# A change to a kernel

A Trainium2 kernel in raw Bass. Each change is traced through the code before it is run; then its result is given, and at the end why.

## The inputs

From the reference program:

~~~python
D_MODEL = 1024
BATCH = 1
SEQ = 512
DEPTH = 1
DEC_BATCH = 8
DEC_SEQ = 1
PAST_LEN = 2048
PAGE_SIZE = 128
D_RNN = 1280
RNN_BLOCKS = 16
RNN_BW = D_RNN // RNN_BLOCKS
CONV_W = 4
LRU_C = 8.0
N_HEADS = 16
N_KV = 4
HEAD_DIM = 64
GROUP = N_HEADS // N_KV
WINDOW = 128
ROPE_THETA = 10000.0
Q_W = N_HEADS * HEAD_DIM
KV_W = N_KV * HEAD_DIM
PEER_HEADS = 8
N_KEYS = 128
N_EXPERTS = N_KEYS * N_KEYS
PEER_DK = 256
PEER_DHALF = PEER_DK // 2
PEER_TOPK = 16
PEER_HK = PEER_HEADS * PEER_TOPK
PEER_CHUNK = 64
EPS = 1e-6
NEG = -1e30
IN_SPLITS = [D_RNN, 2 * D_RNN, 2 * D_RNN + Q_W, 2 * D_RNN + Q_W + KV_W,
             2 * D_RNN + Q_W + 2 * KV_W, 2 * D_RNN + Q_W + 2 * KV_W + D_MODEL]
D_IN = 2 * D_RNN + Q_W + 2 * KV_W + 2 * D_MODEL
kernel_name = "hybrid_rglru_swa_peer_decode_step"
~~~

The reference program's inputs, by name, type and shape:

~~~text
x_prompt: float32 [1, 512, 1024]
x_sample: float32 [8, 1, 1024]
state_conv: float32 [1, 8, 3, 1280]
state_rnn: float32 [1, 8, 1280]
cache_win_k: float32 [1, 8, 128, 4, 64]
cache_win_v: float32 [1, 8, 128, 4, 64]
c_prompt: float32 [1, 1024]
c_sample: float32 [8, 1024]
g_norm1: float32 [1, 1024]
g_norm2: float32 [1, 1024]
g_final: float32 [1024]
w_mod: float32 [1, 1024, 6144]
b_mod: float32 [1, 6144]
w_in: float32 [1, 1024, 6144]
conv_w: float32 [1, 4, 1280]
conv_b: float32 [1, 1280]
w_a: float32 [1, 16, 80, 80]
b_a: float32 [1, 1280]
w_i: float32 [1, 16, 80, 80]
b_i: float32 [1, 1280]
lam: float32 [1, 1280]
w_rnn_out: float32 [1, 1280, 1024]
sinks: float32 [1, 16]
w_attn_out: float32 [1, 1024, 1024]
w_out: float32 [1, 1024, 1024]
w_pq: float32 [1, 1024, 2048]
sub_keys: float32 [1, 8, 2, 128, 128]
u_tab: float32 [1, 16384, 1024]
v_tab: float32 [1, 16384, 1024]
~~~

## The kernel

This version passes the check below. Parts that the changes do not touch are left out, as marked.

~~~python
from contextlib import ExitStack
import concourse.bass as bass
from concourse import mybir
F32 = mybir.dt.float32
U32 = mybir.dt.uint32
ALU = mybir.AluOpType
ACT = mybir.ActivationFunctionType
AX = mybir.AxisListType
P = 128
D = 1024
SEQ = 512
NB = 8
N = SEQ + NB
DC = D // P
RNN = 1280
RC = RNN // P
# ... lines 17 to 19 left out
NH, NKV, HD = 16, 4, 64
G = NH // NKV
HH = HD // 2
KVW = NKV * HD
TILES = SEQ // P
# ... lines 25 to 27 left out
PH, NKEYS, TOPK = 8, 128, 16
NCOND = 1 + NB
# ... lines 30 to 35 left out
BAND = [list(range((P * j) // RBW * RBW // P, (-(-P * (j + 1) // RBW) * RBW - 1) // P + 1)) for j in range(RC)]
CONST_COLS = {}
# ... lines 38 to 40 left out
    CONST_COLS[_name] = (_at, _w)
    _at += _w
NCONST = _at
# ... lines 44 to 50 left out
CT = 2
CP = CT * P
W = CP + NB
TOK = (CP, W)
HALF5 = RC // 2
CW, RW = DC * W, RC * W
LOCAL_COLS = {}
# ... lines 58 to 60 left out
    LOCAL_COLS[_name] = (_at, _w)
    _at += _w
NLOCAL = _at
PIECE_COLS = {"band": 6 * P, "rnn": RC * P, "keys": 4 * P}
OWN, EXTRA = 5, 6
SLOTW = RC * P
NACC = 5
STEPS = CT * NKV
# ... lines 69 to 75 stand in the diff
        ("xr", 2): [("mod", 4)], ("xr", 4): [("modT", 4)], ("xr", 6): [("mod", 5)], ("xr", 8): [("modT", 5)],
        ("v", CT - 1): [("mod", 6)], ("band", RC - 1): [("modT", 6), ("mod", 7)], ("turn", QK_THEN[-2]): [("modT", 7)],
        "scores": [("mod", 8)], ("o", 0): [("modT", 8), ("mod", 9)], ("o", 1): [("modT", 9)],
        "norm": [("mod", 10), ("mod", 11)], "rows": [("modT", 10), ("modT", 11)]}
def _plan():
    def product(ch, name, i=0, pieces=(), cost=0.0):
        NO[ch, name, i] = len(NO)
        COST.append(cost)
        for p in pieces:
            key = (ch,) + p
            if key not in PIECE_NO:
                PIECE_NO[key] = len(PIECE_NO)
                FIRST[key] = len(NO) - 1
            LAST[key] = len(NO)
# ... lines 90 to 92 left out
    def block(ch, name, c):
        product(ch, name, c, ((name, c),), 3.6)
# ... lines 95 to 98 left out
    def chunk(ch):
# ... lines 100 to 114 left out
        for c in QK_THEN:
            block(ch, "qk", c)
            product(ch, "turn", last, (), 0.45)
            mods(ch, ("turn", last))
# ... lines 119 to 126 stand in the diff
            if i + 1 < STEPS:
                product(ch, "s", 2 * i + 2, (), 0.9)
                product(ch, "s", 2 * i + 3, (), 0.9)
            for c in GR_AT[i]:
                block(ch, "gr", c)
            product(ch, "o", i, (), 1.5)
# ... lines 133 to 144 left out
        for c in range(DC):
            block(ch, "out", c)
        product(ch, "norm", 1, (), 3.5)
        mods(ch, "norm")
        for i in range(2 * (CT + ch)):
            product(ch, "rowsx", i, (), 1.0)
        mods(ch, "rows")
# ... lines 152 to 157 stand in the diff
                product(ch, "rowsh", i, (), 1.0)
            if pair == 1:
                if ch:
                    product(ch, "spread", 0, (), 0.9)
                    product(ch, "spread", 1, (), 0.9)
                else:
                    product(1, "norm", 0, (), 3.5)
        for i in range(2):
            product(ch, "gt2", i, (), 0.9)
    mods(0, "first")
    product(0, "norm", 0, (), 3.5)
    mods(0, "second")
    for ch in range(2):
        chunk(ch)
# ... lines 172 to 178 stand in the diff
        late = int(FIRST[p] >= PEER_FROM)
        s = place[late] % (OWN if late else OWN + EXTRA)
        place[late] += 1
        slot[p], after[p] = s, last.get(s, 0)
        count[s] = count.get(s, 0) + 1
        nth[p], last[s] = count[s], LAST[p]
    return slot, nth, after
PIECE_SLOT, PIECE_NTH, PIECE_AFTER = _slots()
EXTRA_OVER = max(LAST[p] for p in PIECES if PIECE_SLOT[p] >= OWN)
HEADS = TILES * PH
GROUPS = 2 * HEADS
PARTS = 4
SAMPLE_HEAD = HEADS - PH
SAMPLE_GROUP = 2 * SAMPLE_HEAD
ORDER = list(range(TILES - 1)) + [TILES, TILES - 1]
LAST_GROUP = [2 * PH * (t + 1) - 1 for t in range(TILES - 1)] + [SAMPLE_GROUP, GROUPS]
def _group(g):
    head, part = divmod(g, 2) if g <= SAMPLE_GROUP else (SAMPLE_HEAD + 1 + (g - SAMPLE_GROUP - 1) // 2, (g - SAMPLE_GROUP - 1) % 2)
    return head, part, next(o for o, last in enumerate(LAST_GROUP) if g <= last)
# ... lines 198 to 204 stand in the diff
U_SLOTS = V_SLOTS = SLOT * (GROUPS + 1)
U_QUARTERS = U_SLOTS // 2
QUAD = 4
V_EARLY, V_LAG = 1.5, 10
DOTS_LAG, TURN_LEAD, SUMS_LAG = 2, 3, 2
WEIGHTS_LAG = PARTS + DOTS_LAG
# ... lines 211 to 239 left out
NWEIGHTS, NINDEX, NTURN = 26, 3, 3
# ... lines 241 to 245 left out
A_H = 0
# ... lines 247 to 257 left out
A_STAGE = A_TURN + 768 + 64
# ... lines 259 to 268 left out
def peer_program(nc, X, Wd, O):
    ctx = ExitStack()
    with ctx:
        def sb(name, shape, dt=F32):
            return ctx.enter_context(nc.sbuf_tensor(name, shape, dt))
        def sem(name):
            return ctx.enter_context(nc.semaphore(name))
        arena = sb("arena", [P, A_END])
        const = sb("const", [P, NLOCAL])
        par = sb("par", [P, NPAR])
        mod = sb("mod", [P, 6 * DC, NCOND])
# ... lines 280 to 286 left out
        turned = ctx.enter_context(nc.psum_tensor("turned", [P, 512], F32))
# ... lines 288 to 300 left out
        ident, ones = cst("ident"), cst("ones")
# ... lines 302 to 333 left out
        hT = area(A_H, CW, DC)
        x1 = area(A_H, CW, DC)
        squares2 = area(A_H + CW, CW, DC)
        rstd2 = area(A_QK + CW, W)
        h2T = area(A_P, CW, DC)
        pq = [area(A_PQ0, CW, DC), area(A_H, CW, DC)]
# ... lines 340 to 353 left out
        stage = [area(A_STAGE + a * 2 * NKEYS, 2 * NKEYS) for a in range(2)]
# ... lines 355 to 364 left out
        fstat = pk[:, 24:28]
        w_s = pk[:, 32:40]
        known = pk[:, 296:296 + 2 * SLOT * NWEIGHTS].rearrange("p (g t k) -> p g t k", g=NWEIGHTS, t=2)
        wcol = [known[:, i, 1, :] for i in range(NWEIGHTS)]
        keyi, posi, pos2 = pku[:, 0:32], pku[:, 32:48], pku[:, 48:80]
# ... lines 370 to 376 stand in the diff
        s_free = [sem(f"s_free{i}") for i in range(NACC)]
        s_d, s_a = sem("s_d"), sem("s_a")
        s_sig0, s_cond = sem("s_sig0"), sem("s_cond")
        s_h = sem("s_h")
        s_sq = sem("s_sq")
        s_tap, s_cv, s_conv = sem("s_tap"), sem("s_cv"), sem("s_conv")
        s_elam, s_lam = sem("s_elam"), sem("s_lam")
        s_tanh, s_decay, s_var, s_root = sem("s_tanh"), sem("s_decay"), sem("s_var"), sem("s_root")
        s_gates, s_state = sem("s_gates"), sem("s_state")
        s_kz, s_rot, s_keyz = sem("s_kz"), sem("s_rot"), sem("s_keyz")
        s_hg = sem("s_hg")
        s_sm, s_exp, s_prob = sem("s_sm"), sem("s_exp"), sem("s_prob")
        s_sv, s_smax, s_sa, s_o = sem("s_sv"), sem("s_smax"), sem("s_sa"), sem("s_o")
        s_stale = sem("s_stale")
# ... lines 391 to 397 stand in the diff
        s_sidx, s_idxread = sem("s_sidx"), sem("s_idxread")
        s_u = [sem(f"s_u{j}") for j in range(SLOT)]
        s_vt = [sem(f"s_vt{j}") for j in range(SLOT)]
        s_urd, s_vrd = sem("s_urd"), sem("s_vrd")
        s_gl, s_wcol = sem("s_gl"), sem("s_wcol")
        s_mask, s_apart, s_turned, s_vidx, s_spread, s_vidxread = [sem(n) for n in ("s_mask", "s_apart", "s_turned", "s_vidx", "s_spread", "s_vidxread")]
        s_gfin = sem("s_gfin")
        s_xin, s_xins = sem("s_xin"), sem("s_xins")
        s_yfree, s_x2, s_rms, s_fin, s_store = sem("s_yfree"), sem("s_x2"), sem("s_rms"), sem("s_fin"), sem("s_store")
        s_passed = sem("s_passed")
        def await_product(eng, ch, name, i=0):
            n = NO[ch, name, i]
            eng.wait_ge(s_ready, n + 1)
            return acc[n % NACC]
        def release(ins, ch, name, i=0):
            ins.then_inc(s_free[NO[ch, name, i] % NACC], 1)
        def await_read(eng, ch, name, i=0):
            n = NO[ch, name, i]
            eng.wait_ge(s_free[n % NACC], n // NACC + 1)
        def await_piece(eng, p):
            s = PIECE_SLOT[p]
            eng.wait_ge(s_w[s], 16 * PIECE_NTH[p])
            return ring[s]
# ... lines 421 to 429 left out
        for ch in range(2):
# ... lines 431 to 447 left out
        block = ctx.enter_context(nc.Block())
        @block.sync
        def _(sp):
# ... lines 451 to 453 left out
            def load(p):
                name, i = p[1], p[2]
                if PIECE_AFTER[p]:
                    sp.wait_ge(s_ready, PIECE_AFTER[p])
# ... lines 458 to 473 left out
            def load_until(p):
                while loaded[0] <= PIECE_NO[p]:
                    load(order[loaded[0]])
                    loaded[0] += 1
            def store_spill(ch, name, i, dst, rows=P):
# ... lines 479 to 481 left out
                await_read(sp, ch, name, i)
                sp.dma_start(dst, spill[k % NSPILL][0:rows, :]).then_inc(s_sp[k % NSPILL], 16)
            def dense():
                sp.dma_start(small[:, 0:DC * NCOND], X["cT"]).then_inc(s_c, 16)
                load_until((0, "mod", 3))
# ... lines 487 to 497 stand in the diff
                for ch in range(2):
                    yield from load_while(NO[ch, "s", 0])
                    if ch == 0:
                        sp.dma_start(O["win_k"], X["keep_k"]).then_inc(s_st, 16)
                        sp.dma_start(O["win_v"], X["keep_v"]).then_inc(s_st, 16)
                    else:
                        yield NO[ch, "s", 0]
                        await_read(sp, ch, "v", 1)
                        sp.dma_start(O["v"], v_row[:, v_slot(1, 1), :]).then_inc(s_st, 16)
                        await_read(sp, ch, "v", CT)
                        sp.dma_start(O["vs"], v_row[0:NB, 3, :]).then_inc(s_st, 16)
                        sp.wait_ge(s_rot, RC + 2)
                        sp.dma_start(O["kT"], qk[:, 2 * G:2 * G + 2, CP - P:W]).then_inc(s_st, 16)
# ... lines 511 to 515 left out
                        sp.dma_start(area(A_CACHE, 2048), X["caches"][:, 0:2048]).then_inc(s_kc, 16)
# ... lines 517 to 519 left out
                        sp.dma_start(area(A_CACHE, 2048), X["caches"][:, 2048:4096]).then_inc(s_vc, 16)
# ... lines 521 to 524 left out
                    sp.dma_start(x1[:, :, 0:n], X["xT"].rearrange("p (c n) -> p c n", c=DC)[:, :, at:at + n]).then_inc(s_xres, 16)
# ... lines 526 to 545 left out
                            store_spill(ch, "keys", n, key_rows[tile_of(ch, t), :, cols] if t < CT else key_srows[:, cols],
                                        rows_of(t))
            def load_stage(head):
                a = head % 2
                if head >= 2:
                    sp.wait_ge(s_idx, head - 1)
                if head != SAMPLE_HEAD:
                    tile, hh = divmod(head - int(head > SAMPLE_HEAD), PH)
                    ch, t = divmod(tile, CT)
                    k = SPILL_NO[ch, "keys", (CT + ch) * (hh // 2) + t]
                    assert k < stored[0]
                    spilled(sp, k)
                    sp.dma_start(stage[a], key_rows[tile, :, hh * 256:(hh + 1) * 256]).then_inc(s_stage[a], 16)
                else:
                    for pair in range(PH // 2):
                        k = SPILL_NO[1, "keys", (CT + 1) * pair + CT]
                        assert k < stored[0]
                        spilled(sp, k)
                    sp.dma_start(stage[a][0:NB * PH, :], key_srows.rearrange("b (h k) -> (b h) k", h=PH)).then_inc(s_stage[a], 16)
            def load_xin(tile):
# ... lines 566 to 570 left out
                if tile == TILES:
                    sp.wait_ge(s_ready, NO[1, "pq", 2 * PH - 1] + 1)
# ... lines 573 to 577 left out
            def store_tile(tile):
                sp.wait_ge(s_fin, ORDER.index(tile) + 1)
                if tile == TILES:
                    sp.dma_start(O["ys"], hcur[1][0:NB, :]).then_inc(s_stores, 16)
                else:
                    sp.dma_start(O["y"][tile + 1], ysum).then_inc(s_store, 16)
            course = Course(dense())
            course.until(PEER_FROM)
            for k in range(QUARTERS + 8):
                if k == 4:
# ... lines 588 to 595 stand in the diff
                        sp.dma_start(eidx_s[e:P:2, :], eidx[SAMPLE_HEAD % NINDEX][0:PH * NB, SLOT * e:SLOT * e + SLOT]).then_inc(s_sidx, 16)
                    load_xin(TILES)
                if k == RANK_FROM[SAMPLE_HEAD] + 7:
                    sp.wait_ge(s_gs, SAMPLE_HEAD + 1)
                    for e in range(2):
                        sp.dma_start(w_s[e:P:2, :], gs[SAMPLE_HEAD % 3][0:PH * NB, SLOT * e:SLOT * e + SLOT]).then_inc(s_sw, 16)
# ... lines 602 to 609 left out
            sp.wait_ge(s_store, 16 * TILES)
# ... lines 611 to 613 left out
        def _(pe):
            issued = [0]
            def take(ch, name, i=0):
                n = NO[ch, name, i]
                assert n == issued[0], (ch, name, i)
                issued[0] += 1
                if n >= NACC:
                    pe.wait_ge(s_free[n % NACC], n // NACC)
                return acc[n % NACC]
            def project(ch, name, c, rhs, ks=DC):
                w = await_piece(pe, (ch, name, c))[:, 0:ks * P].rearrange("p (k m) -> p k m", k=ks)
                a, n = take(ch, name, c), TOK[ch]
# ... lines 626 to 631 stand in the diff
                for what, i in MODS.get(place, ()) if ch == 0 else ():
                    yield NO[0, what, i]
                    if what == "mod":
                        ws = [await_piece(pe, (0, "mod", 4 * i + q))[:, 0:D].rearrange("p (k m) -> p k m", k=DC) for q in range(4)]
                        a = take(0, "mod", i)
                        for k in range(DC):
                            for q in range(4):
                                mm = pe.matmul(a[32 * q:32 * q + 32, 0:P], cond[:, k, :], ws[q][:, k, :], start=(k == 0), stop=(k == DC - 1))
                    else:
                        a = take(0, "modT", i)
                        await_read(pe, 0, "mod", i)
                        mm = pe.transpose(a[:, 0:P], mrow[i], ident)
                    mm.then_inc(s_ready, 1)
            def square_sum(ch, which, squares):
                a, n = take(ch, "norm", which), TOK[ch]
# ... lines 647 to 654 stand in the diff
                n = TOK[ch]
                for j in range(HALF5 * b, HALF5 * b + HALF5):
                    w = await_piece(pe, (ch, "band", j))[:, 0:6 * P].rearrange("p (g i m) -> p g i m", g=2, i=3)
                    for gate in range(2):
                        yield NO[ch, "band", 2 * j + gate]
                        a = take(ch, "band", 2 * j + gate)
                        for i, k in enumerate(BAND[j]):
                            mm = pe.matmul(a[:, 0:n], w[:, gate, i, :], xc[:, k, 0:n], start=(i == 0), stop=(i == len(BAND[j]) - 1))
                        mm.then_inc(s_ready, 1)
# ... lines 664 to 669 stand in the diff
                rows = rows_of(t)
                ws = [await_piece(pe, (ch, "v", c))[:, 0:D].rearrange("p (k n) -> p k n", k=4) for c in range(2)]
                a = take(ch, "v", t)
                for k in range(DC):
                    mm = pe.matmul(a[0:rows, 0:KVW], hT[:, k, t * P:t * P + rows], ws[k // 4][:, k % 4, :],
                                   start=(k == 0), stop=(k == DC - 1))
                mm.then_inc(s_ready, 1)
            def att_scores(ch, i):
# ... lines 678 to 684 left out
                for half in range(2):
                    yield NO[ch, "s", 2 * i + half]
                    a = take(ch, "s", 2 * i + half)
                    for e in range(2):
                        j = 2 * half + e
                        mm = pe.matmul(a[:, e * 2 * P + lo:(e + 1) * 2 * P], qk[:, g // 2 * G + j, t * P:(t + 1) * P],
                                       kz[:, g, t * P + lo:(t + 2) * P], start=True, stop=True)
                    mm.then_inc(s_ready, 1)
            def att_transposes(ch, i):
                pe.wait_ge(s_prob, STEPS * ch + i + 1)
                for kb in range(0 if ch or i >= NKV else 1, 2):
                    yield NO[ch, "t", 2 * i + kb]
                    a = take(ch, "t", 2 * i + kb)
                    for j in range(G):
                        mm = pe.transpose(a[:, j * P:(j + 1) * P], probs[i % 2][:, j, kb * P:kb * P + P], ident)
                    mm.then_inc(s_ready, 1)
            def att_values(ch, i):
                t, g = divmod(i, NKV)
                first = 0 if ch or t else 1
# ... lines 704 to 706 left out
                for kb in range(first, 2):
                    slot = (tile_of(ch, t) - 1 + kb) % 3
                    mm = pe.matmul(a[:, :], v_row[:, slot, g // 2 * P:(g // 2 + 1) * P], probsT[i % 2][:, kb, :],
                                   start=(kb == first), stop=(kb == 1))
                mm.then_inc(s_ready, 1)
            def sample_product(n):
                a = take(1, "sample", n)
                if n == 0:
# ... lines 715 to 720 left out
                    mm = pe.matmul(a[:, P:P + 1], sp_prod, ones[:, 0:1], start=True, stop=True)
                elif n == 1:
                    pe.wait_ge(s_sa, 1)
                    pe.transpose(a[:, 0:P], sp_sT, ident)
                    mm = pe.matmul(a[:, 256:512], cst("sel16")[0:NB, :], v_row[0:NB, 3, :], start=True, stop=True)
                elif n == 2:
                    pe.wait_ge(s_sv, 2)
                    mm = pe.transpose(a[:, 0:P], sp_p[:, 0:P], ident)
                else:
                    pe.wait_ge(s_vc, 16)
                    await_read(pe, 1, "sample", 2)
                    for e in range(2):
# ... lines 733 to 737 left out
                        mm = pe.matmul(a[HD * e:HD * e + HD, 256:256 + NB * NH // 2], sp_v, sp_dg[:, e:P:2], start=True, stop=True)
                mm.then_inc(s_ready, 1)
            def token_rows(ch, name, src):
                for i in range(2 * (CT + ch)):
                    t, h = divmod(i, 2)
                    rows = rows_of(t)
                    yield NO[ch, name, i]
                    a = take(ch, name, i)
# ... lines 746 to 751 stand in the diff
                for c in range(4 * pair, 4 * pair + 4):
                    await_read(pe, ch, "pq", c)
                for t in range(CT + ch):
                    rows = rows_of(t)
                    yield NO[ch, "keys", (CT + ch) * pair + t]
                    a = take(ch, "keys", (CT + ch) * pair + t)
                    for c in range(4):
                        mm = pe.matmul(a[0:rows, c * P:(c + 1) * P], pq[q][:, 4 * h + c, t * P:t * P + rows], wk[:, c, :],
                                       start=True, stop=True)
                    mm.then_inc(s_ready, 1)
            def chunk(ch):
# ... lines 763 to 781 left out
                for c in QK_THEN:
                    yield NO[ch, "qk", c]
                    project(ch, "qk", c, hT)
                    turned_rows(ch, last)
                    yield from modulations(ch, ("turn", last))
                    last = c
# ... lines 788 to 795 stand in the diff
                    if i + 1 < STEPS:
                        yield from att_scores(ch, i + 1)
                    for c in GR_AT[i]:
                        yield NO[ch, "gr", c]
                        project(ch, "gr", c, hT)
# ... lines 801 to 815 left out
                for c in range(DC):
# ... lines 817 to 822 left out
                    project(ch, "attn", c, qk)
                yield NO[ch, "out", 0]
                pe.wait_ge(s_mg, DC * (ch + 1))
# ... lines 826 to 843 stand in the diff
                        yield from token_rows(ch, "rowsh", h2T)
                    if pair == 1:
                        if ch:
                            for h in range(2):
                                yield NO[1, "spread", h]
                                a = take(1, "spread", h)
                                for e in range(2):
                                    await_read(pe, 1, "rowsh", 2 * CT + e)
                                pe.matmul(a[:, :], cst("sel16")[0:NB, :], srows[0:NB, h * 512:(h + 1) * 512],
                                          start=True, stop=True).then_inc(s_ready, 1)
# ... lines 854 to 856 left out
                for h in range(2):
                    yield NO[ch, "gt2", h]
                    if ch == 0:
                        await_read(pe, 0, "modT", NMODS - 2 + h)
                    a = take(ch, "gt2", h)
                    for k in range(4):
                        gain = mod[:, 5 * DC + 4 * h + k, :]
                        if ch:
                            mm = pe.transpose(a[0:NB, k * P:(k + 1) * P], gain[:, 1:NCOND], ident)
                        else:
                            mm = pe.matmul(a[:, k * P:(k + 1) * P], gain[:, 0:1].to_broadcast([P, P]), ident, start=True, stop=True)
                    mm.then_inc(s_ready, 1)
# ... lines 869 to 876 left out
            def turn(g):
                n = TURN_NO[g]
# ... lines 879 to 884 stand in the diff
                pe.matmul(turned[:, 256:256 + SLOT], apart[n % 2][:, 0:P], to_gather, start=True, stop=True).then_inc(s_turned, 1)
            def expert_sums(g, a):
                o = GROUP[g][2]
                first = a == 0 and (g == 0 or GROUP[g - 1][2] != o)
                pe.wait_ge(s_spread, g + 1)
                if first and o:
                    pe.wait_ge(s_yfree, o)
# ... lines 892 to 894 left out
                for h in range(2):
                    for q in range(QUAD):
                        j = QUAD * a + q
                        rows = slice(32 * q, 32 * q + 32) if g != SAMPLE_GROUP else slice(0, 32)
                        mm = pe.matmul(y[rows, h, :], spread[g % NTURN][:, 32 * j:32 * j + 32], rows_v[j][:, h * 512:(h + 1) * 512],
                                       start=first and (g != SAMPLE_GROUP or q == 0), stop=True, skip_group_check=True)
                mm.then_inc(s_vrd, 1)
# ... lines 902 to 913 left out
        def _(act):
            mine = [0]
            def link(ins):
                mine[0] += 1
                ins.then_inc(s_a, 1)
                act.wait_ge(s_a, mine[0])
            eps = prm("eps")
            def take(ch, name, i=0):
                return await_product(act, ch, name, i)
            def modulations(ch, place):
                for what, i in MODS.get(place, ()) if ch == 0 else ():
                    if what == "mod":
                        yield NO[0, "mod", i]
                        a = take(0, "mod", i)
                        release(act.copy(mrow[i], a[:, 0:P]), 0, "mod", i)
            def first_norm_squares(ch):
                act.wait_ge(s_x, 16 * (ch + 1))
                n = TOK[ch]
                for c in range(DC):
                    act.activation(squares1[:, c, 0:n], xT[:, c, 0:n], ACT.Square).then_inc(s_sq, 1)
# ... lines 934 to 939 stand in the diff
                for j in range(HALF5 * b, HALF5 * b + HALF5):
                    for gate, (dst, bias) in enumerate(((gate_r, "ba"), (gate_i, "bi"))):
                        yield NO[ch, "band", 2 * j + gate]
                        a = take(ch, "band", 2 * j + gate)
                        release(act.activation(dst[:, j % HALF5, 0:n], a[:, 0:n], ACT.Sigmoid, bias=prm(bias)[:, j:j + 1]),
                                ch, "band", 2 * j + gate)
                for j in range(HALF5 * b, HALF5 * b + HALF5):
                    await_read(act, ch, "band", 2 * j)
# ... lines 948 to 953 left out
            def roots(ch, b):
                n = TOK[ch]
                for j in range(HALF5 * b, HALF5 * b + HALF5):
                    act.wait_ge(s_var, RC * ch + j + 1)
                    act.activation(root_a[:, j % HALF5, 0:n], root_a[:, j % HALF5, 0:n], ACT.Sqrt).then_inc(s_root, 1)
# ... lines 959 to 975 left out
            def gated(ch, c):
                a, n = take(ch, "gr", c), TOK[ch]
                if ch * RC + c >= 2:
                    act.wait_ge(s_hg, ch * RC + c - 1)
                release(act.activation(gelt[c % 2][:, 0:n], a[:, 0:n], ACT.Gelu), ch, "gr", c)
# ... lines 981 to 1005 left out
            def chunk(ch):
                n = TOK[ch]
                cw, cb = prm("convw", CONV), prm("convb")
                for c in range(RC):
# ... lines 1010 to 1017 left out
                    await_read(act, ch, "xr", c)
# ... lines 1019 to 1040 left out
                for i, c in enumerate(QK_THEN):
                    yield NO[ch, "qk", c]
                    query(ch, c)
                    if i == 1:
                        roots(ch, 1)
# ... lines 1046 to 1051 stand in the diff
                    yield from att_copies(ch, i)
# ... lines 1053 to 1058 stand in the diff
                    yield from modulations(ch, ("o", i))
                for c in range(DC):
                    yield NO[ch, "gate_r", c]
# ... lines 1062 to 1065 left out
                yield NO[ch, "gate_a", 0]
                merge_gate(ch, "gate_a", 0)
                for c in range(DC):
# ... lines 1069 to 1074 stand in the diff
                    act.wait_ge(s_x1, DC * ch + c + 1)
                    act.activation(squares2[:, c, 0:n], x1[:, c, 0:n], ACT.Square).then_inc(s_sq, 1)
                yield NO[ch, "norm", 1]
                root(ch, 1)
                yield from modulations(ch, "norm")
                for i in range(2 * (CT + ch)):
                    yield NO[ch, "rowsx", i]
                    spill_rows(ch, "rowsx", i, rows_of(i // 2))
                for pair in range(PH // 2):
                    for c in range(4 * pair, 4 * pair + 4):
# ... lines 1085 to 1096 stand in the diff
                        yield NO[ch, "rowsh", i]
                        a = take(ch, "rowsh", i)
                        dst = (h_later + [srows] if ch else hcur)[t][0:rows_of(t), h * 512:(h + 1) * 512]
                        release(act.copy(dst, a[0:rows_of(t), :]), ch, "rowsh", i)
# ... lines 1101 to 1110 left out
            def dense():
                act.wait_ge(s_c, 16)
                act.wait_ge(s_cond, 1)
                act.activation(cond[:, :, 0:NCOND], cT, ACT.Sigmoid).then_inc(s_sig0, 1)
                act.wait_ge(s_par, 16)
# ... lines 1116 to 1146 left out
            def turn(g):
                n = TURN_NO[g]
                if g >= NTURN:
                    act.wait_ge(s_vrd, 2 * (g - NTURN + 1))
# ... lines 1151 to 1158 left out
                    act.wait_ge(s_vidxread, n - NTURN + 1)
                act.wait_ge(s_turned, n + 1)
                act.copy(vidx[n % NTURN], turned[:, 256:256 + SLOT]).then_inc(s_vidx, 1)
# ... lines 1162 to 1167 stand in the diff
                rows = P if tile < TILES else NB
                dst = ysum if tile < TILES else hcur[1]
                act.copy(dst[0:rows, :].rearrange("p (h n) -> p h n", h=2), y[0:rows, :, :]).then_inc(s_yfree, 1)
            def root_mean_square(o):
# ... lines 1172 to 1175 left out
                act.activation(junk[0:rows, :], src[0:rows, :], ACT.Square, accum_out=fstat[0:rows, 0:1]).then_inc(s_rms, 1)
                act.wait_ge(s_rms, 2 * o + 1)
                act.activation(fstat[0:rows, 1:2], fstat[0:rows, 0:1], ACT.Sqrt, bias=eps[0:rows, :], scale=1.0 / D).then_inc(s_rms, 1)
# ... lines 1179 to 1198 left out
        def _(dve):
            mine = [0]
            ranked = [0]
            def link(ins):
                mine[0] += 1
                ins.then_inc(s_d, 1)
                dve.wait_ge(s_d, mine[0])
# ... lines 1206 to 1230 left out
            def scale_rows(ch, which, dst, src, r):
# ... lines 1232 to 1234 left out
                for c in range(DC):
                    ins = dve.tensor_tensor(dst[:, c, 0:n], src[:, c, 0:n], r[:, 0:n], ALU.mult)
                link(ins)
            def gains(shift, g):
                gain = mod[:, shift + DC:shift + 2 * DC, :]
                link(dve.scalar_tensor_tensor(gain, gain, 1.0, g.unsqueeze(2).to_broadcast([P, DC, NCOND]), ALU.add, ALU.mult))
            def modulate(ch, shift, rows, to):
                gain = mod[:, shift + DC:shift + 2 * DC, :]
# ... lines 1243 to 1261 left out
            def sample_conv():
# ... lines 1263 to 1266 left out
                dve.wait_ge(s_conv0, 16)
# ... lines 1268 to 1275 left out
            def variances(ch, b):
                n = TOK[ch]
                for j in range(HALF5 * b, HALF5 * b + HALF5):
                    dve.wait_ge(s_decay, RC * ch + j + 1)
                    i, sq = j % HALF5, gelt[j % 2][:, 0:n]
# ... lines 1281 to 1294 stand in the diff
                    link(dve.tensor_tensor(xc[:, js, CP:W], xc[:, js, CP:W], gate_i[:, :, CP:W], ALU.add))
                    dve.tensor_copy(st_h[:, js, :], xc[:, js, CP - 1:W]).then_inc(s_gates, 1)
                else:
                    dve.tensor_copy(st_h[:, js, 0:1], xc[:, js, CP - 1:CP]).then_inc(s_gates, 1)
            def rotate(ch, c):
                n = TOK[ch]
                a = await_product(dve, ch, "turn", c)
                dve.tensor_tensor(a[:, 0:n], a[:, 0:n], cst("sin")[:, 0:n], ALU.mult)
                link(dve.tensor_tensor(qk[:, c, 0:n], qk[:, c, 0:n], cst("cos")[:, 0:n], ALU.mult))
                release(dve.tensor_tensor(qk[:, c, 0:n], qk[:, c, 0:n], a[:, 0:n], ALU.add), ch, "turn", c)
                await_read(dve, ch, "turn", c)
                dve.sem_inc(s_rot, 1)
# ... lines 1307 to 1316 left out
            mask = cst("mask")
# ... lines 1318 to 1351 left out
            def gate_rows(ch, c):
                n = TOK[ch]
                await_read(dve, ch, "gr", c)
                dve.tensor_tensor(xc[:, c, 0:n], xc[:, c, 0:n], gelt[c % 2][:, 0:n], ALU.mult).then_inc(s_hg, 1)
            def sample_queries():
# ... lines 1357 to 1363 left out
                for kk in range(2):
                    ins = dve.tensor_tensor(sp_prod.rearrange("p (b k h) -> p b k h", b=NB, k=2)[:, :, kk, :],
# ... lines 1366 to 1409 left out
            def residual(ch, c):
# ... lines 1411 to 1415 left out
                await_read(dve, ch, "out", c)
                if ch:
                    dve.tensor_tensor(x1[:, c, CP:W], x1[:, c, CP:W], sgt[:, NB * c:NB * c + NB], ALU.add).then_inc(s_x1, 1)
                else:
                    dve.sem_inc(s_x1, 1)
            def chunk(ch):
                n = TOK[ch]
                if ch:
                    await_product(dve, 0, "keys", CT * PH // 2 - 1)
# ... lines 1425 to 1435 left out
                    for k in range(A_SPILLS - NSPILL, A_SPILLS):
                        spilled(dve, k)
# ... lines 1438 to 1444 stand in the diff
                    if c == 9:
                        place_keys(ch)
                yield NO[ch, "band", 2 * RC - 1]
                variances(ch, 1)
# ... lines 1449 to 1459 stand in the diff
                yield NO[ch, "turn", QK_THEN[-1]]
                rotate(ch, QK_THEN[-1])
# ... lines 1462 to 1465 left out
                for i in range(STEPS):
                    if i + 1 < STEPS:
                        yield from att_mask(ch, i + 1)
# ... lines 1469 to 1474 stand in the diff
                    yield NO[ch, "o", i]
                    att_output(ch, i)
                    yield from modulations(ch, ("o", i))
                await_read(dve, ch, "o", STEPS - 1)
# ... lines 1479 to 1514 left out
            def dense():
# ... lines 1516 to 1525 left out
                for i in range(4):
                    await_read(dve, 0, "modT", i)
# ... lines 1528 to 1531 left out
            def dot_products(g, js):
                o = GROUP[g][2]
                if js[0] == 0:
                    if g >= 2:
                        dve.wait_ge(s_wcol, g - 1)
                    if g == 0 or GROUP[g - 1][2] != o:
                        tile = ORDER[o]
                        for h in range(2):
                            if tile == TILES:
                                await_read(dve, 1, "spread", h)
                            else:
                                await_read(dve, tile // CT, "rowsh", 2 * (tile % CT) + h)
# ... lines 1544 to 1548 left out
                ranked[0] += 1
                ins.then_inc(s_top, 1)
                dve.wait_ge(s_top, ranked[0])
# ... lines 1552 to 1558 stand in the diff
                    x = stage[a][:, s * NKEYS:(s + 1) * NKEYS]
                    for r in range(2):
                        b = best[:, s, 8 * r:8 * r + 8]
# ... lines 1562 to 1597 left out
            def sieves():
                dve.wait_ge(s_const, 16)
# ... lines 1600 to 1604 left out
            def turn(g):
# ... lines 1606 to 1612 left out
            def shares(head):
# ... lines 1614 to 1617 left out
                elif head >= 3:
                    dve.wait_ge(s_wcol, FIRST_GROUP[head - 2])
                dve.tensor_scalar(gs[head % 3], fexp, frec, None, ALU.mult).then_inc(s_gs, 1)
                dve.wait_ge(s_gs, head + 1)
            def add_residual(o):
# ... lines 1623 to 1630 stand in the diff
                    dve.wait_ge(s_xins, 16)
                dve.tensor_tensor(dst[0:rows, :], dst[0:rows, :], x[0:rows, :], ALU.add).then_inc(s_x2, 1)
            def final_norm(o):
                tile = ORDER[o]
                rows = P if tile < TILES else NB
                dst = ysum if tile < TILES else hcur[1]
# ... lines 1637 to 1725 left out
def kernel(**inputs):
# ... lines 1727 to 1775 left out
    const = np.zeros((P, NCONST), np.float32)
# ... lines 1777 to 1789 left out
    turn = np.zeros((P, P))
# ... lines 1791 to 1812 left out
    sent, X, Wd, O = {}, {}, {}, {}
# ... lines 1814 to 1819 left out
    for name, shape in outs.items():
        O[name] = nc.dram_tensor(f"out_{name}", shape, F32, kind="ExternalOutput").ap()
# ... lines 1822 to 1830 left out
        rows = rows.reshape(NB, P - 1, NKV, HD)
# ... lines 1832 to 1836 left out
~~~

## The check

Each version is built for the chip and then run in the instruction-level simulator with its race detector on. The run must end, and the outputs must be finite and agree with the reference within bounds. A version can fail by a data race, a semaphore race, a deadlock, NaN or inf, wrong values, a read of memory that it has not written, or a refusal by the build. The simulator fills memory that was never written with NaN and refuses most reads of bytes that still belong to an earlier tile.

## Change 1, to the kernel above

~~~diff
--- before.py
+++ after.py
@@ -69,7 +69,8 @@
 NO, PIECE_NO, LAST, FIRST = {}, {}, {}, {}
 COST = []
 QK_FIRST, QK_THEN = (8, 9, 0, 1), (2, 3, 4, 5, 6, 7)
-GR_AT = ((0,), (1,), (2, 3), (4,), (5,), (6, 7), (8,), (9,))
+GR_EARLY = 2
+GR_AT = ((2,), (3,), (4,), (5,), (6,), (7,), (8,), (9,))
 SAMPLE_AT = {1: 0, 2: 1, 3: 2, 4: 3}
 NMODS = 6 * DC // 4
 MODS = {"first": [("mod", 0), ("mod", 1)], "second": [("mod", 2), ("mod", 3)] + [("modT", i) for i in range(4)],
@@ -119,8 +120,10 @@
             last = c
         product(ch, "turn", last, (), 0.45)
         mods(ch, "scores")
+        block(ch, "gr", 0)
         product(ch, "s", 0, (), 0.9)
         product(ch, "s", 1, (), 0.9)
+        block(ch, "gr", 1)
         for i in range(STEPS):
             for kb in range(0 if ch or i >= NKV else 1, 2):
                 product(ch, "t", 2 * i + kb, (), 1.0)
@@ -152,6 +155,8 @@
         for pair in range(PH // 2):
             for c in range(4 * pair, 4 * pair + 4):
                 block(ch, "pq", c)
+                if ch == 0 and c == 1:
+                    product(0, "first", 0, (("keys", 0),), 0.5)
             for t in range(CT + ch):
                 product(ch, "keys", (CT + ch) * pair + t, (("keys", pair),), 0.9)
             for i in range(0 if pair else 2 * (CT + ch)):
@@ -172,7 +177,7 @@
 _plan()
 PIECES = sorted(PIECE_NO, key=PIECE_NO.get)
 NPRODUCTS = len(NO)
-PEER_FROM = NO[0, "keys", 0] + 1
+PEER_FROM = NO[0, "first", 0] + 1
 def _slots():
     slot, nth, after, last, count, place = {}, {}, {}, {}, {}, [0, 0]
     for p in PIECES:
@@ -198,7 +203,8 @@
 GROUP = [_group(g) for g in range(GROUPS + 1)]
 FIRST_GROUP = [next(g for g, (head, _, _) in enumerate(GROUP) if head == h) for h in range(HEADS + 1)]
 TURN_NO = [g if g < SAMPLE_GROUP else g - 1 for g in range(GROUPS + 1)]
-RANK_FROM = [PARTS * g - 2 * PARTS for g in FIRST_GROUP]
+RANK_FROM = [PARTS * g - 2 * PARTS + 2 * int(h == 1) for h, g in enumerate(FIRST_GROUP)]
+STAGE_AT = [f + 1 if h in (1, CT * PH) else f - 1 for h, f in enumerate(RANK_FROM)]
 HALF_WAY = NO[1, "keys", 0] + 1
 HALF_QUARTER = PARTS * (2 * PH * CT - 2)
 LAST_QUARTER = HALF_QUARTER + 20
@@ -370,7 +376,7 @@
         eidx_s = pku[:, 80:88]
         eidx = [pku[:, 88 + TOPK * a:88 + TOPK * (a + 1)] for a in range(NINDEX)]
         vidx = [pku[:, 88 + TOPK * NINDEX + SLOT * a:88 + TOPK * NINDEX + SLOT * (a + 1)] for a in range(NTURN)]
-        s_c, s_par, s_x, s_const, s_conv0 = sem("s_c"), sem("s_par"), sem("s_x"), sem("s_const"), sem("s_conv0")
+        s_c, s_par, s_x, s_const, s_const2, s_conv0 = [sem(n) for n in ("s_c", "s_par", "s_x", "s_const", "s_const2", "s_conv0")]
         s_cs, s_xres, s_kc, s_vc = sem("s_cs"), sem("s_xres"), sem("s_kc"), sem("s_vc")
         s_w = [sem(f"s_w{i}") for i in range(OWN + EXTRA)]
         s_ready = sem("s_ready")
@@ -391,7 +397,6 @@
         s_mg, s_x1 = sem("s_mg"), sem("s_x1")
         s_sp = [sem(f"s_sp{i}") for i in range(NSPILL)]
         s_st = sem("s_st")
-        s_first = sem("s_first")
         s_stage = [sem(f"s_stage{i}") for i in range(2)]
         s_top, s_fv, s_fexp, s_idx, s_gs = sem("s_top"), sem("s_fv"), sem("s_fexp"), sem("s_idx"), sem("s_gs")
         s_sw, s_stores = sem("s_sw"), sem("s_stores")
@@ -487,11 +492,13 @@
                 sp.dma_start(xT[:, :, 0:CP], X["xT"].rearrange("p (c n) -> p c n", c=DC)[:, :, 0:CP]).then_inc(s_x, 16)
                 sp.dma_start(par[:, :], X["par"]).then_inc(s_par, 16)
                 a, b = CONST_COLS["ident"][0], LOCAL_COLS["ident"][0]
-                sp.dma_start(const[:, b:b + 4 * P], X["const"][:, a:a + 4 * P]).then_inc(s_const, 16)
+                sp.dma_start(const[:, b:b + 2 * P], X["const"][:, a:a + 2 * P]).then_inc(s_const, 16)
+                load_until((0, "mod", 15))
+                a, b = CONST_COLS["mask"][0], LOCAL_COLS["mask"][0]
+                sp.dma_start(const[:, b:b + 2 * P], X["const"][:, a:a + 2 * P]).then_inc(s_const2, 16)
                 a, b, w = CONST_COLS["iota"][0], LOCAL_COLS["iota"][0], TOPK + NKV + 3 * P
-                sp.dma_start(const[:, b:b + w], X["const"][:, a:a + w]).then_inc(s_const, 16)
+                sp.dma_start(const[:, b:b + w], X["const"][:, a:a + w]).then_inc(s_const2, 16)
                 sp.dma_start(states[:, RC * 3:RC * 27], X["conv_state"]).then_inc(s_conv0, 16)
-                load_until((0, "mod", 7))
                 for name in ("cos", "sin"):
                     a, b = CONST_COLS[name][0], LOCAL_COLS[name][0]
                     sp.dma_start(const[:, b:b + CP], X["const"][:, a:a + CP]).then_inc(s_cs, 16)
@@ -588,8 +595,8 @@
                     sp.dma_start(gfin, X["gfin"]).then_inc(s_gfin, 16)
                 if k < len(LIMITS):
                     course.until(LIMITS[k])
-                if k - 1 in RANK_FROM[1:]:
-                    load_stage(RANK_FROM.index(k - 1, 1))
+                if k in STAGE_AT[1:]:
+                    load_stage(STAGE_AT.index(k, 1))
                 if k == RANK_FROM[SAMPLE_HEAD] + 5:
                     sp.wait_ge(s_idx, SAMPLE_HEAD + 1)
                     for e in range(2):
@@ -626,6 +633,8 @@
                 for k in range(ks):
                     if name == "xr" and c == 0:
                         pe.wait_ge(s_h, 2 * DC * ch + k + 1)
+                    if name == "pq" and c == 0:
+                        pe.wait_ge(s_h, 2 * DC * ch + DC + k + 1)
                     mm = pe.matmul(a[:, 0:n], w[:, k, :], rhs[:, k, 0:n], start=(k == 0), stop=(k == ks - 1))
                 mm.then_inc(s_ready, 1)
             def modulations(ch, place):
@@ -647,8 +656,11 @@
                 for k in range(DC):
                     mm = pe.matmul(a[:, 0:n], ones, squares[:, k, 0:n], start=(k == 0), stop=(k == DC - 1))
                 mm.then_inc(s_ready, 1)
+            def sum_early(k):
+                pe.wait_ge(s_sq, DC + k + 1)
+                return pe.matmul(turned[:, 0:CP], ones, squares2[:, k, 0:CP], start=(k == 0), stop=(k == DC - 1), skip_group_check=True)
             def first_norm(ch):
-                pe.wait_ge(s_const, 32)
+                pe.wait_ge(s_const, 16)
                 pe.wait_ge(s_sq, ch * 2 * DC + DC)
                 square_sum(ch, 0, squares1)
             def bands(ch, b):
@@ -664,6 +676,7 @@
             def turned_rows(ch, c):
                 a, n = take(ch, "turn", c), TOK[ch]
                 await_read(pe, ch, "qk", c)
+                pe.wait_ge(s_const2, 32)
                 pe.wait_ge(s_cs, 32 * (ch + 1))
                 pe.matmul(a[:, 0:n], cst("turn"), qk[:, c, 0:n], start=True, stop=True).then_inc(s_ready, 1)
             def values(ch, t):
@@ -746,6 +759,14 @@
                     for k in range(4):
                         mm = pe.transpose(a[0:rows, k * P:(k + 1) * P], src[:, 4 * h + k, t * P:t * P + rows], ident)
                     mm.then_inc(s_ready, 1)
+            def first_scores():
+                wk = await_piece(pe, (0, "keys", 0))[:, 0:4 * P].rearrange("p (c k) -> p c k", c=4)
+                yield NO[0, "first", 0]
+                a = take(0, "first", 0)
+                for c in range(2):
+                    await_read(pe, 0, "pq", c)
+                    mm = pe.matmul(a[:, c * P:(c + 1) * P], pq[0][:, c, 0:P], wk[:, c, :], start=True, stop=True)
+                mm.then_inc(s_ready, 1)
             def key_products(ch, pair):
                 q, h = divmod(pair, 2)
                 wk = await_piece(pe, (ch, "keys", pair))[:, 0:4 * P].rearrange("p (c k) -> p c k", c=4)
@@ -788,8 +809,12 @@
                 yield NO[ch, "turn", last]
                 turned_rows(ch, last)
                 yield from modulations(ch, "scores")
+                yield NO[ch, "gr", 0]
+                project(ch, "gr", 0, hT)
                 yield NO[ch, "s", 0]
                 yield from att_scores(ch, 0)
+                yield NO[ch, "gr", 1]
+                project(ch, "gr", 1, hT)
                 for i in range(STEPS):
                     yield NO[ch, "t", 2 * i + 1] - 1
                     yield from att_transposes(ch, i)
@@ -826,18 +851,24 @@
                 for c in range(DC):
                     yield NO[ch, "out", c]
                     project(ch, "out", c, mg)
+                    if ch == 0 and c:
+                        sum_early(c - 1)
                 yield NO[ch, "norm", 1]
-                pe.wait_ge(s_sq, ch * 2 * DC + 2 * DC)
-                square_sum(ch, 1, squares2)
+                if ch == 0:
+                    take(0, "norm", 1)
+                    sum_early(DC - 1).then_inc(s_ready, 1)
+                else:
+                    pe.wait_ge(s_sq, ch * 2 * DC + 2 * DC)
+                    square_sum(ch, 1, squares2)
                 yield from modulations(ch, "norm")
                 yield from token_rows(ch, "rowsx", x1)
                 yield from modulations(ch, "rows")
-                yield NO[ch, "pq", 0]
-                pe.wait_ge(s_h, ch * 2 * DC + 2 * DC)
                 for pair in range(PH // 2):
                     for c in range(4 * pair, 4 * pair + 4):
                         yield NO[ch, "pq", c]
                         project(ch, "pq", c, h2T)
+                        if ch == 0 and c == 1:
+                            yield from first_scores()
                     yield NO[ch, "keys", (CT + ch) * pair]
                     yield from key_products(ch, pair)
                     if pair == 0:
@@ -879,6 +910,7 @@
                 pe.wait_ge(s_apart, n + 1)
                 if n == 0:
                     pe.wait_ge(s_mask, 1)
+                    await_read(pe, 0, "norm", 1)
                 else:
                     pe.wait_ge(s_spread, SAMPLE_GROUP if g == SAMPLE_GROUP + 1 else g)
                 pe.matmul(turned[:, 0:SLOT * 32], apart[n % 2][:, P:2 * P], to_rows, start=True, stop=True)
@@ -934,6 +966,8 @@
             def root(ch, which):
                 n = TOK[ch]
                 a = take(ch, "norm", which)
+                if ch == 0 and which:
+                    a = turned
                 release(act.activation((rstd, rstd2)[which][:, 0:n], a[:, 0:n], ACT.Sqrt, bias=eps, scale=1.0 / D), ch, "norm", which)
             def gate_batch(ch, b):
                 n = TOK[ch]
@@ -1046,6 +1080,8 @@
                     yield from modulations(ch, ("turn", last))
                     last = c
                 yield from modulations(ch, "scores")
+                yield NO[ch, "gr", 0]
+                gated(ch, 0)
                 yield NO[ch, "s", 1]
                 att_exp(ch, 0)
                 for i in range(STEPS):
@@ -1053,6 +1089,8 @@
                     if i + 1 < STEPS:
                         yield NO[ch, "s", 2 * i + 3]
                         att_exp(ch, i + 1)
+                    if i == 0:
+                        gated(ch, 1)
                     for c in GR_AT[i]:
                         yield NO[ch, "gr", c]
                         gated(ch, c)
@@ -1069,6 +1107,9 @@
                     if c + 1 < DC:
                         yield NO[ch, "gate_a", c + 1]
                         merge_gate(ch, "gate_a", c + 1)
+                if ch == 0:
+                    yield NO[ch, "out", 0]
+                    act.activation(fstat[:, 3:4], eps, ACT.Sqrt)
                 for c in range(DC):
                     yield NO[ch, "out", c]
                     take(ch, "out", c)
@@ -1085,12 +1126,13 @@
                         yield NO[ch, "pq", c]
                         a = take(ch, "pq", c)
                         release(act.copy(pq[c // PH][:, c % PH, 0:n], a[:, 0:n]), ch, "pq", c)
+                        if ch == 0 and c == 1:
+                            yield NO[0, "first", 0]
+                            a = take(0, "first", 0)
+                            release(act.copy(stage[0], a[:, 0:2 * NKEYS]), 0, "first", 0)
                     for t in range(CT + ch):
                         m = (CT + ch) * pair + t
                         yield NO[ch, "keys", m]
-                        if ch == 0 and m == 0:
-                            a = take(ch, "keys", 0)
-                            act.copy(stage[0], a[:, 0:2 * NKEYS]).then_inc(s_first, 1)
                         spill_rows(ch, "keys", m, rows_of(t))
                     for i in range(0 if pair else 2 * (CT + ch)):
                         t, h = divmod(i, 2)
@@ -1162,6 +1204,9 @@
                 act.copy(spread[g % NTURN], turned[:, 0:SLOT * 32]).then_inc(s_spread, 1)
             def take_sums(o):
                 tile = ORDER[o]
+                if o == TILES:
+                    act.activation(fstat[:, 3:4], eps, ACT.Sqrt)
+                    return
                 act.wait_ge(s_vrd, 2 * (LAST_GROUP[o] + 1))
                 if 0 < tile < TILES:
                     act.wait_ge(s_store, 16 * tile)
@@ -1281,14 +1326,15 @@
                     link(dve.tensor_tensor(sq, gate_r[:, i, 0:n], gate_r[:, i, 0:n], ALU.mult))
                     dve.scalar_tensor_tensor(root_a[:, i, 0:n], sq, 1.0, root_a[:, i, 0:n], ALU.add, ALU.mult).then_inc(s_var, 1)
                     link(dve.tensor_tensor(gate_i[:, i, 0:n], gate_i[:, i, 0:n], xc[:, j, 0:n], ALU.mult))
-            def scans(ch, b):
+            def scans(ch, b, js):
                 n = TOK[ch]
-                for j in range(HALF5 * b, HALF5 * b + HALF5):
+                for j in js:
                     i = j % HALF5
                     dve.wait_ge(s_root, RC * ch + j + 1)
                     link(dve.tensor_tensor(gate_i[:, i, 0:n], gate_i[:, i, 0:n], root_a[:, i, 0:n], ALU.mult))
                     link(dve.tensor_tensor_scan(xc[:, j, 0:CP], gate_r[:, i, 0:CP], gate_i[:, i, 0:CP],
                                                 st_h[:, j, 0:1] if ch else 0.0, ALU.mult, ALU.add))
+            def scanned(ch, b):
                 js = slice(HALF5 * b, HALF5 * b + HALF5)
                 if ch:
                     link(dve.tensor_tensor(xc[:, js, CP:W], gate_r[:, :, CP:W], prm("h0", RC)[:, js, :], ALU.mult))
@@ -1438,7 +1484,8 @@
                 yield from modulations(ch, ("band", RC - 1))
                 variances(ch, 0)
                 yield NO[ch, "qk", 9]
-                scans(ch, 0)
+                scans(ch, 0, range(HALF5))
+                scanned(ch, 0)
                 for c in QK_FIRST[:-1]:
                     yield NO[ch, "turn", c]
                     rotate(ch, c)
@@ -1449,11 +1496,18 @@
                 yield NO[ch, "turn", QK_FIRST[-1]]
                 rotate(ch, QK_FIRST[-1])
                 yield NO[ch, "qk", 3]
-                scans(ch, 1)
+                scans(ch, 1, (5, 6))
+                yield NO[ch, "turn", QK_THEN[0]]
+                rotate(ch, QK_THEN[0])
+                scans(ch, 1, (7, 8))
+                yield NO[ch, "turn", QK_THEN[1]]
+                rotate(ch, QK_THEN[1])
+                scans(ch, 1, (9,))
+                scanned(ch, 1)
                 if ch:
                     dve.wait_ge(s_gates, 4)
                     dve.sem_inc(s_state, 1)
-                for c in QK_THEN[:-1]:
+                for c in QK_THEN[2:-1]:
                     yield NO[ch, "turn", c]
                     rotate(ch, c)
                     yield from modulations(ch, ("turn", c))
@@ -1469,6 +1523,9 @@
                         if ch:
                             yield NO[ch, "gr", GR_AT[i][-1]]
                         att_normalise(ch, i + 1)
+                    if i == 0:
+                        for c in range(GR_EARLY):
+                            gate_rows(ch, c)
                     for c in GR_AT[i]:
                         yield NO[ch, "gr", c]
                         gate_rows(ch, c)
@@ -1552,7 +1609,7 @@
             def best_keys(head):
                 a = head % 2
                 if head == 0:
-                    dve.wait_ge(s_first, 1)
+                    await_read(dve, 0, "first", 0)
                 else:
                     dve.wait_ge(s_stage[a], 16 * (head // 2 + a if a else head // 2))
                 for s in range(2):
@@ -1623,8 +1680,13 @@
                 tile = ORDER[o]
                 rows = P if tile < TILES else NB
                 dst, x, gain = (ysum, xin, gt2p) if tile < TILES else (hcur[1], xin_s, gt2s)
-                dve.wait_ge(s_yfree, o + 1)
-                link(dve.tensor_tensor(dst[0:rows, :], dst[0:rows, :], gain[0:rows, :], ALU.mult))
+                if o < TILES:
+                    dve.wait_ge(s_yfree, o + 1)
+                    link(dve.tensor_tensor(dst[0:rows, :], dst[0:rows, :], gain[0:rows, :], ALU.mult))
+                else:
+                    dve.wait_ge(s_store, 16 * tile)
+                    dve.wait_ge(s_vrd, 2 * (LAST_GROUP[o] + 1))
+                    link(dve.tensor_tensor(dst.rearrange("p (h n) -> p h n", h=2), y[:, :, :], gain.rearrange("p (h n) -> p h n", h=2), ALU.mult))
                 if tile < TILES:
                     dve.wait_ge(s_xin, 16 * (tile + 1))
                 else:
~~~

### Trace

1. The diff, in order.
 - Plan: `gr` 0 moves ahead of the score products and `gr` 1 to right after `s` 1; `GR_AT` changes. New product `(0,"first",0)` after `pq` 1, carrying piece `("keys",0)`. `PEER_FROM` becomes `NO[0,"first",0] + 1`. `STAGE_AT` and a shifted `RANK_FROM[1]`.
 - Semaphores: `s_const2` is new, `s_first` goes.
 - Sync: the constant load splits into ident+ones, mask, iota; `load_until` moves to piece `mod` 15; stage loads follow `STAGE_AT`.
 - PE: per-k `s_h` waits for `pq` 0; `sum_early` into PSUM `turned[:, 0:CP]`; `first_scores`; `turn(0)` gains `await_read(pe, 0, "norm", 1)`.
 - ACT: `root(0,1)` reads `turned`; dummy Sqrt into `fstat[:, 3:4]`; copy of `first` into `stage[0]`; `take_sums` returns early for o == TILES.
 - DVE: `scans` split around rotations; early `gate_rows`; `best_keys(0)` waits by `await_read`; the last `add_residual` reads `y`.

2. Constants. `s_const` now gets one DMA, 16, and PE waits for 16 in `first_norm`, before the square sum and before any transpose by `ident`. Mask and iota give `s_const2` 32, and `turned_rows` waits 32 before `cst("turn")`. DVE reaches the masks only after rotations that await a `turn` product, so it inherits that order. Does `load_until((0,"mod",15))` stall ahead of the constants? It brings the loads to 16 pieces over 11 slots; piece 15 lands in slot 4 after piece 4, a piece of `mod` 1, whose product needs only `cond`. That is product 1 and precedes the norm that needs `ones`. Closed.

3. `sum_early`. For c = 1 PE issues `out` 1, then waits `s_sq >= 9`. ACT's first square follows `s_x1` 1, which follows `out` 0. For c = 7 the wait is 15, and the tail call waits 16 and increments `s_ready`. No cycle. The group has `start` at k = 0 only, in its own bank; intervening projects write accumulators. The skill page on TensorE says matmuls start and complete in program order, so the one increment covers all eight. ACT reads `turned` after `await_product`, and `turn(0)` waits for that read's release. Ordered.

4. `pq` 0 waits 2*8*ch + 8 + k + 1: for ch 0, 9 to 16; for ch 1, 25 to 32. The last equals the removed wait. The increments of the modulation are in left-out lines; the `xr` wait uses the same per-k form. Nothing printed contradicts it.

5. `gr` early. Plan, PE and ACT all place `gr` 0 before `s` 0 and `gr` 1 after `s` 1. For `gr` 2 ACT waits `s_hg >= 1`, which DVE gives in `gate_rows(ch, 0)` at i == 0, before its own `gr` 2. DVE's normalise for i+1 precedes it and needs scores that PE issued earlier. No cycle seen. The split scans keep per-j `s_root` waits, and `scanned` follows j = 9.

6. `first_scores` and the ring. Sync loads pieces in `PIECE_NO` order. The plan now registers `(0,"keys",0)` at `first`, between `pq` 1 and `pq` 2. The later line `product(ch, "keys", ..., (("keys", pair),), 0.9)` still carries the piece, so `LAST[key] = len(NO)` moves to `NO[0,"keys",1] + 1`, after `pq` 2 and `pq` 3. Can the slot of `keys` 0 be wanted by `pq` 2 or `pq` 3 before that?

7. Late or early. `late = int(FIRST[p] >= PEER_FROM)`. `FIRST` of `keys` 0 is `NO[0,"first",0]`, one below `PEER_FROM`, so it is early, modulo 11. `pq` 2 is the very next product, so `FIRST` equals `PEER_FROM`: late. It is the first late piece, `place[1]` = 0, slot 0 of OWN. `pq` 3 takes slot 1. So `keys` 0 must not sit in slot 0 or 1.

8. Counting early pieces ahead of `keys` 0. `mod`: 12 products of 4, 48, and `MODS` places all twelve no later than "norm". Input projection: `D_IN` = 6144 columns, 48 blocks of 128: `xr` 10, `gr` 10, `qk` 10, `v` 2, `gate_r` 8, `gate_a` 8. `band` 10. Output-side blocks: `rnn`, `attn`, `out`, 8 each, 24. That is 130; `pq` 0 and 1 make 132. The plan lines for `rnn` and some others are left out, but D = 1024 output columns give 8 blocks each. So `keys` 0 has `place[0]` = 132, and 132 % 11 = 0: slot 0.

9. Checking against the old plan. There `pq` 0 to 3 were indices 130 to 133+1 counted from... corrected: indices 130 to 133, and `keys` 0 was 134, slot 2, the last early piece. The first late piece, `pq` 4 in slot 0, followed a piece already consumed, and any piece following `keys` 0 in slot 2 came after the key products. So the old order had no such constraint; the new one does.

10. Following it. `after[p]` for `pq` 2 is `last[0]` = `LAST[(0,"keys",0)]`, set when `keys` 0 took slot 0 one piece before. `load` emits `sp.wait_ge(s_ready, PIECE_AFTER[p])`, that is `NO[0,"keys",1] + 1`, before the DMA of `pq` 2. PE's `project(0,"pq",2)` waits on `await_piece` for that DMA. `s_ready` grows only by PE products in order, and `pq` 2 comes before `keys` 0 and 1; `key_products` even awaits the read of `pq` 2 and 3. Sync waits for PE, PE waits for Sync. No other path loads the piece. All queues then stop.

11. Remaining places. `first` copies into `stage[0]` and releases; DVE awaits that. Both dummy Sqrt writes are on ACT alone in the printed lines. `add_residual(TILES)` waits `s_vrd` before reading `y` on 128 rows; rows beyond 8 hold what the quadrant matmuls wrote, and only 8 are used afterwards. These are reached only after step 10's stop.

12. Weighing: the ring cycle does not depend on timing, only on the count 132, and it comes in chunk 0 before any peer work can begin. The forecast is a hang, with the remaining doubt in the left-out plan lines that fix the piece count.

Verdict before the run: it deadlocks (chance of passing: 7 in 100).

### Result

The version deadlocked.

~~~text
DeadlockException: Deadlock detected!
simulate(): machine quiescent with 7 timeline(s) still parked — deadlock:
  Core 0: ACT waits for PE, PE waits for SP, SP waits for ACT.
  Core 0: ACT is stuck at I-6515 (TensorCopy, kernel.py:1128): s_ready (Sem121) is 171 and must be >= 172. PE I-2383 (Matmult, kernel.py:638) would add 1, but comes 8 instructions after I-2375, where PE is stuck; 220 more instructions would add to it.
  Core 0: PE is stuck at I-2375 (EventSemaphore, just before kernel.py:638): s_w0 (Sem110) is 208 and must be >= 224. SP I-338 (DMACopy, kernel.py:472) would add 16, but comes 2 instructions after I-334, where SP is stuck; 23 more instructions would add to it.
  Core 0: SP is stuck at I-334 (DMACopy, kernel.py:488): s_free3 (Sem125) is 34 and must be >= 35. ACT I-6520 (TensorCopy, kernel.py:1039) would add 1, but comes 3 instructions after I-6515, where ACT is stuck; 43 more instructions would add to it.
  Core 0: DVE is stuck at I-9188 (EventSemaphore, just before kernel.py:1603): s_free0 (Sem122) is 35 and must be >= 36. ACT I-6525 (TensorCopy, kernel.py:1142) would add 1, but comes 6 instructions after I-6515, where ACT is stuck; 43 more instructions would add to it.
  Core 0: PL is stuck at I-13158 (EventSemaphore, just before kernel.py:1741): s_urd (Sem189) is 0 and must be >= 1. DVE I-19064 (ISA, kernel.py:1603) would add 1, but comes 2 instructions after I-9188, where DVE is stuck; 519 more instructions would add to it.
~~~

## Trying a fix

Steps 7 to 10 found this ring cycle. `s_w0` at 208 is 13 loads, ending with `keys` 0; PE's 224 is `pq` 2, product 171. SP is parked at `s_free3` 35, product 173, `keys` 0, likely in `store_spill`. Keeping `pq` 2 and 3 early gives slots 1 and 2.

~~~diff
--- before.py
+++ after.py
@@ -182,5 +182,5 @@
     slot, nth, after, last, count, place = {}, {}, {}, {}, {}, [0, 0]
     for p in PIECES:
-        late = int(FIRST[p] >= PEER_FROM)
+        late = int(FIRST[p] > NO[0, "keys", 0])
         s = place[late] % (OWN if late else OWN + EXTRA)
         place[late] += 1
~~~

`pq` 2 and 3 become pieces 133 and 134 in slots 1 and 2, whose earlier users are long consumed. `pq` 4 takes slot 0 only after both key products. No piece is added to the EXTRA slots, so `EXTRA_OVER` stays. The risk is an interleaving in left-out lines that needs `pq` 4 sooner, or a fault in the peer phase that the stop hid, such as the new Sqrt writes. A pass is likelier than not. Chance of passing: 77 in 100.

The patched version passed the check.

The run confirms that keeping `pq` 2 and 3 early, which moves `pq` 2 out of slot 0, ends the stop; the patched version was not run on a chip. It does not show that the new `Sqrt` writes or `STAGE_AT` are needed or sound alone. Piece numbers 133 and 134 rest on left-out plan lines. The patch cures the fault. It gives up loading `pq` 4 before `keys` 1 is multiplied. A separate piece for `first` might also end the cycle, but that was not run, and the load code is partly left out.

## Why change 1 failed

The rule is the code's: `PIECE_AFTER` lets a slot be refilled only after its last reader, so a piece used between two uses of another must sit elsewhere. Before the change `keys` 0 was registered at its own products, and nothing needed a piece between its first use and its last. A chip would hang too: the Trainium skill's "Debugging Trainium Hangs" names unsatisfiable semaphore waits as a cause (not run).

The trace in hindsight. The forecast was right, and steps 6 to 8 decided it. The result agrees with their count, which rested on left-out plan lines: 208 = 13 × 16, though any early count from 133 to 143, keys 0 included, puts 13 pieces in slot 0.

Step 10, "Sync waits for PE", is false as to where SP stopped: SP is parked on ACT, `s_free3` 34 of 35. The load of `pq` 2, I-338, comes after that stop in SP's order; the lines of `load_while` that would show why are left out.

Step 11, "These are reached only after step 10's stop", is false for the copy of `first`: `s_ready` 171 and `s_free0` 35 show product 170 issued and released. It is false also for the first dummy Sqrt, which ACT issues before it takes `out` 0. Step 11, "only 8 are used afterwards", is false as well: `ORDER` is [0, 1, 2, 4, 3], so `add_residual(TILES)` handles tile 3, whose 128 rows all go to `ysum` and are stored.

Step 12, "before any peer work can begin", is false: DVE I-9188 waits for product 175, rowsh 0, likely in `dot_products`, and PL already waits for `s_urd`.

No second fault was named, and the patched version showed none.

To carry over. When a ring piece is registered for an earlier first use but keeps its later last use, recount its slot and check that no piece needed between the two uses gets the same slot.
